# A change to a kernel

A Trainium2 kernel in Tile. Each change is traced through the code before it is run; then its result is given, and at the end why.

## The reference

~~~python
import jax
import jax.numpy as jnp
from jax import lax
import numpy as np
D_MODEL = 1024
BATCH = 1
SEQ = 1024
DEPTH = 1
DEC_BATCH = 8
DEC_SEQ = 4
PAST_LEN = 8192
PAGE_SIZE = 128
N_META = 16
CONV_WIDTH = 3
CONV_DIM = D_MODEL // 2
CONV_GROUPS = 8
RET_HEADS = 8
RET_HEAD_DIM = (D_MODEL // 2) // RET_HEADS
RET_DIM = RET_HEADS * RET_HEAD_DIM
MIX_DIM = CONV_DIM + RET_DIM
IN_COLS = 3 * CONV_DIM + 4 * RET_DIM
D_FF = -(-8 * D_MODEL // (3 * 256)) * 256
CHUNK = 128
ROPE_BASE = 10000.0
EPS = 1e-6
GN_EPS = 1e-5
kernel_name = 'hymba_conv_retnet_step'
def _log_gamma():
    return jnp.asarray(np.log1p(-(2.0 ** (-5.0 - np.arange(RET_HEADS)))), dtype=jnp.float32)
def _rmsnorm(x, g):
    xf = x.astype(jnp.float32)
    y = xf * lax.rsqrt(jnp.mean(xf * xf, axis=-1, keepdims=True) + EPS)
    return (y * g.astype(jnp.float32)).astype(x.dtype)
def _rope(t, pos):
    half = RET_HEAD_DIM // 2
    inv = ROPE_BASE ** (-jnp.arange(half, dtype=jnp.float32) / half)
    ang = pos[:, None] * inv[None, :]
    cos = jnp.cos(ang)[None, :, None, :]
    sin = jnp.sin(ang)[None, :, None, :]
    t1, t2 = t[..., :half], t[..., half:]
    return jnp.concatenate([t1 * cos - t2 * sin, t1 * sin + t2 * cos], axis=-1)
def _retention_block(S, q, k, v, log_gamma):
    L = q.shape[1]
    idx = jnp.arange(L, dtype=jnp.float32)
    diff = idx[:, None] - idx[None, :]
    decay = jnp.where(diff[None] >= 0,
                      jnp.exp(jnp.maximum(diff, 0.0)[None] * log_gamma[:, None, None]), 0.0)
    scores = jnp.einsum('nihd,njhd->nhij', q, k) * decay[None]
    intra = jnp.einsum('nhij,njhe->nihe', scores, v)
    q_decay = jnp.exp((idx + 1.0)[:, None] * log_gamma[None, :])
    cross = jnp.einsum('nihd,nhde->nihe', q * q_decay[None, :, :, None], S)
    k_decay = jnp.exp((L - 1.0 - idx)[:, None] * log_gamma[None, :])
    S_new = (jnp.exp(L * log_gamma)[None, :, None, None] * S
             + jnp.einsum('njhd,njhe->nhde', k * k_decay[None, :, :, None], v))
    return intra + cross, S_new
def _retention(q, k, v, S0, log_gamma):
    N, L, H, D = q.shape
    lead = L % CHUNK
    outs = []
    S = S0
    if lead:
        o, S = _retention_block(S, q[:, :lead], k[:, :lead], v[:, :lead], log_gamma)
        outs.append(o)
    n_chunks = (L - lead) // CHUNK
    if n_chunks:
        def split(t):
            return t[:, lead:].reshape(N, n_chunks, CHUNK, H, D).swapaxes(0, 1)
        def step(S_c, qkv):
            o_c, S_c = _retention_block(S_c, qkv[0], qkv[1], qkv[2], log_gamma)
            return S_c, o_c
        S, o = lax.scan(step, S, (split(q), split(k), split(v)))
        outs.append(o.swapaxes(0, 1).reshape(N, n_chunks * CHUNK, H, D))
    return jnp.concatenate(outs, axis=1), S
def _layer(x, pos, conv_buf, ret_state, log_gamma, norm1_g, w_in, w_conv, ret_norm_g, w_out,
           norm2_g, w_gate, w_up, w_down):
    N, L, _ = x.shape
    xn = _rmsnorm(x, norm1_g)
    z = xn @ w_in
    cuts = [CONV_DIM, 2 * CONV_DIM, 3 * CONV_DIM, 3 * CONV_DIM + RET_DIM,
            3 * CONV_DIM + 2 * RET_DIM, 3 * CONV_DIM + 3 * RET_DIM]
    b_gate, c_gate, h, q, k, v, g = jnp.split(z, cuts, axis=-1)
    u = c_gate * h
    ext = jnp.concatenate([conv_buf.astype(u.dtype), u], axis=1)
    conv = sum(w_conv[j] * ext[:, j:j + L] for j in range(CONV_WIDTH))
    conv_out = b_gate * conv
    new_conv_buf = ext[:, L:]
    qh = _rope(q.astype(jnp.float32).reshape(N, L, RET_HEADS, RET_HEAD_DIM), pos)
    kh = _rope(k.astype(jnp.float32).reshape(N, L, RET_HEADS, RET_HEAD_DIM), pos) * (RET_HEAD_DIM ** -0.5)
    vh = v.astype(jnp.float32).reshape(N, L, RET_HEADS, RET_HEAD_DIM)
    o, S_new = _retention(qh, kh, vh, ret_state.astype(jnp.float32), log_gamma)
    mu = jnp.mean(o, axis=-1, keepdims=True)
    var = jnp.mean(jnp.square(o - mu), axis=-1, keepdims=True)
    o = ((o - mu) * lax.rsqrt(var + GN_EPS)).reshape(N, L, RET_DIM) * ret_norm_g.astype(jnp.float32)
    ret_out = (jax.nn.silu(g.astype(jnp.float32)) * o).astype(x.dtype)
    x = x + jnp.concatenate([conv_out, ret_out], axis=-1) @ w_out
    xn = _rmsnorm(x, norm2_g)
    x = x + (jax.nn.silu(xn @ w_gate) * (xn @ w_up)) @ w_down
    return x, new_conv_buf, S_new.astype(x.dtype)
def setup_inputs(seed: int = 0) -> dict:
    key = jax.random.key(seed)
    ks = jax.random.split(key, 16)
    f32 = jnp.float32
    def nrm(k, shape, scale):
        return jax.random.normal(k, shape, f32) * scale
    return {
        'x_prompt': nrm(ks[0], (BATCH, SEQ, D_MODEL), 1.0),
        'x_sample': nrm(ks[1], (DEC_BATCH, DEC_SEQ, D_MODEL), 1.0),
        'state_conv': nrm(ks[2], (DEPTH, DEC_BATCH, CONV_WIDTH - 1, CONV_DIM), 1.0),
        'state_ret': nrm(ks[3], (DEPTH, DEC_BATCH, RET_HEADS, RET_HEAD_DIM, RET_HEAD_DIM), 1.0),
        'meta_tokens': nrm(ks[4], (N_META, D_MODEL), 1.0),
        'norm1_g': 1.0 + nrm(ks[5], (DEPTH, D_MODEL), 0.02),
        'w_in': nrm(ks[6], (DEPTH, D_MODEL, IN_COLS), D_MODEL ** -0.5),
        'w_conv': nrm(ks[7], (DEPTH, CONV_WIDTH, CONV_DIM), CONV_WIDTH ** -0.5),
        'ret_norm_g': 1.0 + nrm(ks[8], (DEPTH, RET_DIM), 0.02),
        'w_out': nrm(ks[9], (DEPTH, MIX_DIM, D_MODEL), MIX_DIM ** -0.5),
        'norm2_g': 1.0 + nrm(ks[10], (DEPTH, D_MODEL), 0.02),
        'w_gate': nrm(ks[11], (DEPTH, D_MODEL, D_FF), D_MODEL ** -0.5),
        'w_up': nrm(ks[12], (DEPTH, D_MODEL, D_FF), D_MODEL ** -0.5),
        'w_down': nrm(ks[13], (DEPTH, D_FF, D_MODEL), D_FF ** -0.5),
        'final_norm_g': 1.0 + nrm(ks[14], (D_MODEL,), 0.02),
    }
def reference(x_prompt, x_sample, state_conv, state_ret, meta_tokens, norm1_g, w_in, w_conv,
              ret_norm_g, w_out, norm2_g, w_gate, w_up, w_down, final_norm_g):
    log_gamma = _log_gamma()
    n_p = x_prompt.shape[0]
    meta = jnp.broadcast_to(meta_tokens.astype(x_prompt.dtype)[None], (n_p, N_META, D_MODEL))
    xp = jnp.concatenate([meta, x_prompt], axis=1)
    xs = x_sample
    pos_p = jnp.arange(xp.shape[1], dtype=jnp.float32)
    pos_s = PAST_LEN + jnp.arange(xs.shape[1], dtype=jnp.float32)
    conv_p, ret_p, conv_s, ret_s = [], [], [], []
    for l in range(DEPTH):
        params = (norm1_g[l], w_in[l], w_conv[l], ret_norm_g[l], w_out[l], norm2_g[l],
                  w_gate[l], w_up[l], w_down[l])
        zero_conv = jnp.zeros((n_p, CONV_WIDTH - 1, CONV_DIM), xp.dtype)
        zero_ret = jnp.zeros((n_p, RET_HEADS, RET_HEAD_DIM, RET_HEAD_DIM), jnp.float32)
        xp, cb_p, rs_p = _layer(xp, pos_p, zero_conv, zero_ret, log_gamma, *params)
        xs, cb_s, rs_s = _layer(xs, pos_s, state_conv[l], state_ret[l], log_gamma, *params)
        conv_p.append(cb_p)
        ret_p.append(rs_p)
        conv_s.append(cb_s)
        ret_s.append(rs_s)
    y_prompt = _rmsnorm(xp, final_norm_g)[:, N_META:]
    y_sample = _rmsnorm(xs, final_norm_g)
    return (y_prompt, y_sample, jnp.stack(conv_p), jnp.stack(ret_p), jnp.stack(conv_s), jnp.stack(ret_s))
_drawn_inputs = setup_inputs
def setup_inputs(seed=0):
    import zlib
    import numpy as np
    out = dict(_drawn_inputs(seed))
    spreads = {}
    factors = {'ret_norm_g': 8.0, 'norm2_g': 4.756, 'final_norm_g': 2.877}
    for name, (base, spread) in spreads.items():
        noise = np.random.default_rng([zlib.crc32(name.encode()), seed]).standard_normal(out[name].shape)
        drawn = base * np.exp(spread * noise) if base else spread * noise
        out[name] = jnp.asarray(drawn.astype(out[name].dtype))
    for name, factor in factors.items():
        out[name] = (out[name] * factor).astype(out[name].dtype)
    return out
~~~

## The kernel

This version passes the check below. Parts that the changes do not touch are left out, as marked.

~~~python
import contextlib
import numpy as np
import concourse.bass as bass
import concourse.bacc as bacc
import concourse.tile as tile
from concourse import mybir
from concourse.bass_utils import run_bass_kernel_spmd
from concourse.masks import make_identity
F32 = mybir.dt.float32
F32R = mybir.dt.float32r
AF = mybir.ActivationFunctionType
ALU = mybir.AluOpType
AX = mybir.AxisListType
P = 128
DM = 1024
SEQ = 1024
NS = 8
TS = 4
NSAMP = NS * TS
NMETA = 16
NTOK = SEQ + NSAMP
NALL = NTOK + NMETA
PAST = 8192
CW = 3
CD = 512
H = 8
HD = 64
NPAIR = H // 2
KT = DM // P
NFF = 22
EPS = 1e-6
GN_EPS = 1e-5
BASE = 10000.0
META = np.r_[12:16, 0:12]
SETS = 2
SW = 544
WALL = [544, 528]
WTOK = [544, 512]
OFF = [0, 544]
OOFF = [0, 544]
RB = 5 * P
HT = 528
SO = [0, 272]
PO = [240, 512]
NDP = 9
NPL = NFF - 2 * NDP
DBLOCKS = [(0, 2), (2, 4), (4, 6), (6, 9)]
C_CONV_B, C_CONV_C, C_CONV_H, C_Q, C_K, C_V, C_G = 0, 4, 8, 12, 16, 20, 24
def _tables():
    half = HD // 2
    inv = (BASE ** (-np.arange(half) / half)).astype(np.float32)
    pos = np.concatenate([
        NMETA + np.arange(SEQ // 2), np.tile(PAST + np.arange(TS), NS),
# ... lines 54 to 73 left out
    smask[:NSAMP] = scale * np.exp(-(t[:, None, None] + 1) * lg[None, :, None]) * (
        (t[None, None, :] >= t[:, None, None]) & (n[None, None, :] == n[:, None, None]))
    sgam = np.ones((P, H))
    sgam[:NSAMP] = np.exp((t + 1)[:, None] * lg[None, :])
    sgam2 = sgam * sgam / HD
# ... lines 79 to 94 left out
    offs, cols, at = {}, [], 0
    for k, a in parts.items():
        a = np.asarray(a, np.float32).reshape(P, -1)
        offs[k] = (at, a.shape[1])
        cols.append(a)
        at += a.shape[1]
    return (np.ascontiguousarray(cos_t), np.ascontiguousarray(sin_t),
            np.ascontiguousarray(np.concatenate(cols, axis=1)), offs)
def _build(nc, t, offs, ncols):
    with tile.TileContext(nc) as tc:
        _body(nc, tc, t, offs, ncols)
def _body(nc, tc, t, offs, ncols):
    PSUM = bass.MemoryType.PSUM
    V, S, G, T, D = nc.vector, nc.scalar, nc.gpsimd, nc.tensor, nc.sync
    HW = SW // 2
    with contextlib.ExitStack() as ctx:
        cst = ctx.enter_context(tc.tile_pool(name="cst", bufs=1))
        wts = ctx.enter_context(tc.tile_pool(name="wts", bufs=4))
        rows = ctx.enter_context(tc.tile_pool(name="rows", bufs=62))
        acc = ctx.enter_context(tc.tile_pool(name="acc", bufs=3, space=PSUM))
        aux = ctx.enter_context(tc.tile_pool(name="aux", bufs=2, space=PSUM))
        dram = ctx.enter_context(tc.tile_pool(name="dram", bufs=1, space=bass.MemoryType.DRAM))
        def ut(name, dt=F32):
            return rows.tile([P, SW], dt, tag="u", name=name)
        def v2(x, n):
            return x[:, :2 * n].rearrange("p (g n) -> p g n", g=2)
        ident = cst.tile([P, P], F32, name="ident")
        ones = cst.tile([P, P], F32, name="ones")
        V.memset(ones, 1.0)
        gains = cst.tile([P, 3 * KT + 4 + 4 * CW], F32, name="gains")
        g1 = gains[:, 0:KT]
        g2 = gains[:, KT:2 * KT]
        gf = gains[:, 2 * KT:3 * KT]
        rng = gains[:, 3 * KT:3 * KT + 4]
        wcv = gains[:, 3 * KT + 4:]
        def load_w(ap, n):
            raw = wts.tile([P, 512], F32, tag="wraw", name="wraw", bufs=5)
            D.dma_start(raw[:, :n], ap)
            return raw
        def split_u(raw, n):
            hi = wts.tile([P, 512], F32R, tag="whi", name="whi")
            S.activation(hi[:, :n], raw[:, :n], AF.Copy)
            lo = wts.tile([P, 512], F32R, tag="wlo", name="wlo")
            V.tensor_tensor(lo[:, :n], raw[:, :n], hi.bitcast(F32)[:, :n], ALU.subtract)
            return hi, lo
        def split_w(ap, n=1024):
            return [split_u(load_w(ap[:, o:min(n, o + 512)], min(512, n - o)), min(512, n - o))
                    for o in range(0, n, 512)]
        def split_x(src, n, name, gain=None):
            hi, lo = ut(name + "h", F32R), ut(name + "l", F32R)
            if gain is None:
                S.activation(hi[:, :n], src, AF.Copy)
                V.tensor_tensor(lo[:, :n], src, hi.bitcast(F32)[:, :n], ALU.subtract)
            else:
                S.activation(hi[:, :n], src, AF.Copy, scale=gain)
                V.scalar_tensor_tensor(lo[:, :n], src, gain, hi.bitcast(F32)[:, :n], ALU.mult, ALU.subtract)
            return hi, lo
        def bank(name):
            return acc.tile([P, 2, 512], F32, tag="acc", name=name)
        def mm_k(ps, w, k, xk, n, first, last, groups=(0, 1)):
            hi, lo = w[k // 4]
            sl = slice((k % 4) * P, (k % 4 + 1) * P)
            for i, (wt, part) in enumerate(((hi, 0), (hi, 1), (lo, 0))):
                for g in groups:
                    T.matmul(ps[:, g, :n], wt[:, sl], xk[part][:, g * n:(g + 1) * n],
                             start=(first and i == 0), stop=(last and i == 2))
        def proj(w, xs, n, name, fill=None):
            ps = bank(name)
            for k in range(len(xs)):
                mm_k(ps, w, k, xs[k], n, k == 0, k == len(xs) - 1)
                if fill is not None and k % 2 == 1:
                    next(fill, None)
            return ps[:, :, :n]
        def rsqrt(r, a, tmp):
            S.activation(tmp, a, AF.Sqrt)
            V.reciprocal(r, tmp)
            V.scalar_tensor_tensor(tmp, r, -0.5, r, ALU.mult, ALU.mult)
            V.tensor_tensor(tmp, tmp, a, ALU.mult)
            V.scalar_tensor_tensor(r, tmp, 1.5, r, ALU.add, ALU.mult)
        def rms_compact(sets, name):
            blocks = [(i, o, min(P, w - o)) for i, (_, w) in enumerate(sets) for o in range(0, w, P)]
            tot = len(blocks)
            ps = aux.tile([P, 512], F32, tag="aux", name=name + "p")
            a = cst.tile([P, 16], F32, tag="rms", name=name + "a", bufs=6)
            V.memset(a, 1.0)
            for q in range(len(sets[0][0])):
                for i, (c, o, n) in enumerate(blocks):
                    T.matmul(ps[:n, q * tot + i:q * tot + i + 1], sets[c][0][q][:, o:o + n], ones[:, 0:1],
                             start=True, stop=True)
                i = 0
                while i < tot:
                    j, n = i, blocks[i][2]
                    while j < tot and blocks[j][2] == n:
                        j += 1
                    if q == 0:
                        V.tensor_scalar(a[:n, i:j], ps[:n, i:j], 1.0 / DM, EPS, ALU.mult, ALU.add)
                    else:
                        V.scalar_tensor_tensor(a[:n, i:j], ps[:n, q * tot + i:q * tot + j], 1.0 / DM, a[:n, i:j],
                                               ALU.mult, ALU.add)
                    i = j
            r = cst.tile([P, 16], F32, tag="rms", name=name + "r", bufs=6)
            tmp = cst.tile([P, 16], F32, tag="rms", name=name + "t", bufs=6)
            rsqrt(r[:, :tot], a[:, :tot], tmp[:, :tot])
            return r, blocks
        def rms_rows(r, blocks, sets, name, dst):
            tot = len(blocks)
            pt = aux.tile([P, 512], F32, tag="aux", name=name + "q")
            T.transpose(pt[:tot, :P], r[:, :tot], ident)
            rt = cst.tile([16, P], F32, tag="rt", name=name + "rt", bufs=2)
            S.activation(rt[:tot], pt[:tot, :P], AF.Copy)
            dr = dram.tile([1, 16 * P], F32, name=name + "d")
            G.dma_start(dr[0, :tot * P].rearrange("(b p) -> b p", p=P), rt[:tot])
            for c in range(len(sets)):
                at = next(i for i, x in enumerate(blocks) if x[0] == c) * P
                for ap, o, w in dst[c]:
                    G.dma_start(ap, dr[0:1, at + o:at + o + w].broadcast_to([P, w]))
        def w_in(j):
            return split_w(t["w_in"][j])
        with contextlib.ExitStack() as mid_ctx:
            early_ctx = contextlib.ExitStack()
            early = early_ctx.enter_context(tc.tile_pool(name="early", bufs=1))
            xraw = [early.tile([P, NALL], F32, name=f"x{k}") for k in range(KT)]
            raws = [[x[:, OFF[s]:OFF[s] + WALL[s]] for s in range(SETS)] for x in xraw]
            def load_x(k, a=0, b=NALL):
                D.dma_start(xraw[k][:, a:b], t["x"][k * P:(k + 1) * P, a:b])
            def first_w(j):
                raw = [wts.tile([P, 512], F32, tag="wraw", name="wraw", bufs=5) for _ in range(2)]
                hi = [wts.tile([P, 512], F32R, tag="whi", name="whi") for _ in range(2)]
                lo = [wts.tile([P, 512], F32R, tag="wlo", name="wlo") for _ in range(2)]
                def load(a, b):
                    D.dma_start(raw[a // 4][:, (a % 4) * P:(a % 4 + b - a) * P], t["w_in"][j][:, a * P:b * P])
                def split(a, b):
                    sl = slice((a % 4) * P, (a % 4 + b - a) * P)
                    u = a // 4
                    S.activation(hi[u][:, sl], raw[u][:, sl], AF.Copy)
                    V.tensor_tensor(lo[u][:, sl], raw[u][:, sl], hi[u].bitcast(F32)[:, sl], ALU.subtract)
                return list(zip(hi, lo)), load, split
            wparts = ((0, 1), (1, 4), (4, 8))
            w0, l0, s0 = first_w(C_K)
            w1, l1, s1 = first_w(C_K + 1)
            l0(0, 1)
            load_x(0, 0, SW // 2)
            D.dma_start(gains, t["gains"])
            load_x(0, SW // 2, OFF[1])
            l1(0, 1)
            load_x(0, OFF[1], NALL)
            load_x(1)
            l0(1, 4)
            l1(1, 4)
            load_x(2)
            load_x(3)
            l0(4, 8)
            l1(4, 8)
            for k in range(4, KT):
                load_x(k)
            make_identity(nc, ident)
            xn = [[None] * KT for _ in range(SETS)]
            ss = [ut("ss") for _ in range(SETS)]
            first = [(w0, 0, bank("pk00")), (w0, 1, bank("pk01")), (w1, 0, bank("pk10"))]
            for k in range(KT):
                for a, b in wparts:
                    if k == a:
                        s0(a, b)
                        if a > 0:
                            s1(a, b)
                for s in range(SETS):
                    if k == 0 and s == 0:
                        h = SW // 2
                        hi, lo = ut("xnh", F32R), ut("xnl", F32R)
                        for c in (slice(0, h), slice(h, SW)):
                            S.activation(hi[:, c], raws[0][0][:, c], AF.Copy, scale=g1[:, 0:1])
                            V.scalar_tensor_tensor(lo[:, c], raws[0][0][:, c], g1[:, 0:1], hi.bitcast(F32)[:, c],
                                                   ALU.mult, ALU.subtract)
                        xn[0][0] = (hi, lo)
                        s1(0, 1)
                        continue
                    xn[s][k] = split_x(raws[k][s], WALL[s], "xn", g1[:, k:k + 1])
                for w, s, ps in first:
                    mm_k(ps, w, k, xn[s][k], WALL[s] // 2, k == 0, k == KT - 1)
            def stage(ps, s):
                n = WALL[s] // 2
                st = ut("stg")
                S.activation(v2(st, n), ps, AF.Copy)
                return v2(st, n)
# ... lines 279 to 282 left out
            for k in range(KT):
                for s in range(SETS):
                    n = WALL[s]
                    if k == 0:
                        S.activation(ss[s][:, :n], raws[k][s], AF.Square)
                    else:
                        S.activation(raws[k][s], raws[k][s], AF.Square)
                        V.tensor_tensor(ss[s][:, :n], ss[s][:, :n], raws[k][s], ALU.add)
            def rotate(ps, n):
                rot = ut("rot")
                for qd in range(4):
                    sw = qd ^ 1
                    S.activation(v2(rot[qd * 32:(qd + 1) * 32], n), ps[sw * 32:(sw + 1) * 32], AF.Copy)
                return rot
# ... lines 297 to 300 left out
            nsets = [([ss[s]], WALL[s]) for s in range(SETS)]
            rc, blocks = rms_compact(nsets, "n1")
            rstd = [ut("rstd") for _ in range(SETS)]
            w = w_in(C_K + 3)
            for s in range(SETS):
                staged.append(stage(proj(w, xn[s], nall[s], "pk3"), s))
                if s == 0:
                    rms_rows(rc, blocks, nsets, "n1", [[(rstd[s][:, :WALL[s]], 0, WALL[s])] for s in range(SETS)])
            cosr, sinr = [], []
            for s in range(SETS):
# ... lines 311 to 320 left out
            mid = mid_ctx.enter_context(tc.tile_pool(name="mid", bufs=1))
            tab = mid.tile([P, ncols], F32, name="tab")
            G.dma_start(tab, t["tab"])
            def tb(name):
                o, n = offs[name]
                return tab[:, o:o + n]
            def rope(ps, s, n, name):
                rot = rotate(ps, n)
                o = ut(name)
                V.tensor_tensor(v2(o, n), ps, v2(cosr[s], n), ALU.mult)
                V.tensor_tensor(rot[:, :2 * n], rot[:, :2 * n], sinr[s][:, :2 * n], ALU.mult)
                V.tensor_tensor(o[:, :2 * n], o[:, :2 * n], rot[:, :2 * n], ALU.add)
                return o
            kT = []
            vt = [mid.tile([P, 4, 512], F32, name=f"v{s}") for s in range(SETS)]
            vs = mid.tile([NSAMP, 512], F32, name="vs")
            vm = mid.tile([NMETA, 512], F32, name="vm")
            def v_rows(vT, j, s):
                pt = aux.tile([P, 4, P], F32, tag="aux", name="pvt")
                for b in range(4):
                    T.transpose(pt[:, b, :], vT[:, b * P:(b + 1) * P], ident)
                S.activation(vt[s][:, :, j * P:(j + 1) * P], pt, AF.Copy)
                ex, ne = (vs, NSAMP) if s == 0 else (vm, NMETA)
                pe = aux.tile([P, P], F32, tag="aux", name="pve")
                T.transpose(pe[:ne], vT[:, 512:512 + ne], ident)
                S.activation(ex[:, j * P:(j + 1) * P], pe[:ne], AF.Copy)
# ... lines 347 to 365 left out
            SC = slice(512, 544)
            state = mid.tile([P, NPAIR, P], F32, name="state")
            G.memset(state, 0.0)
            def group_norm(po, np_, gname, g2name):
                mu = mid.tile([P, H], F32, tag="gn", name="mu", bufs=8)
                V.tensor_reduce(mu[:np_], po[:np_], AX.X, ALU.add)
                V.tensor_scalar(mu[:np_], mu[:np_], -1.0 / HD, None, ALU.mult)
                d = mid.tile([P, H, HD], F32, tag="gd", name="d", bufs=2)
                V.tensor_tensor(d[:np_], po[:np_], mu[:np_].unsqueeze(2).broadcast_to([np_, H, HD]), ALU.add)
                sq = mid.tile([P, H, HD], F32, tag="gs", name="sq", bufs=1)
                S.activation(sq[:np_], d[:np_], AF.Square)
                a = mid.tile([P, H], F32, tag="gn", name="va", bufs=8)
                V.tensor_reduce(a[:np_], sq[:np_], AX.X, ALU.add)
                V.tensor_tensor(a[:np_], a[:np_], tb(g2name)[:np_], ALU.mult)
                V.tensor_scalar(a[:np_], a[:np_], GN_EPS, None, ALU.add)
                r = mid.tile([P, H], F32, tag="gn", name="gr", bufs=8)
                tmp = mid.tile([P, H], F32, tag="gn", name="gt", bufs=8)
# ... lines 383 to 386 left out
            def finish_norm(d, np_, dst):
                pt = aux.tile([P, 4, P], F32, tag="aux", name="pot")
                df = d.rearrange("p h e -> p (h e)")
                for j in range(4):
                    T.transpose(pt[:, j, :np_], df[:np_, j * P:(j + 1) * P], ident[:np_, :np_])
                for j in range(4):
                    S.activation(dst(j), pt[:, j, :np_], AF.Copy)
            def meta_and_samples():
                pk = aux.tile([P, 512], F32, tag="aux", name="pkm")
                for j in range(4):
                    T.transpose(pk[:NMETA, j * P:(j + 1) * P], kT[j][1][:, 512:528], ident)
                kmd = mid.tile([P, H, HD], F32, tag="kd", name="kmd", bufs=2)
# ... lines 399 to 401 left out
                ps = aux.tile([P, NPAIR, P], F32, tag="aux", name="ps0")
                kf = kmd.rearrange("p h d -> p (h d)")
                for j in range(4):
                    T.matmul(ps[:, j, :], kf[:NMETA, j * P:(j + 1) * P], vm[:, j * P:(j + 1) * P],
                             start=True, stop=True)
                for hh in range(2):
                    sl = slice(hh * HD, (hh + 1) * HD)
                    V.tensor_copy(state[sl, :, sl], ps[sl, :, sl])
                pk = aux.tile([P, 512], F32, tag="aux", name="pks")
# ... lines 411 to 415 left out
                for p in range(2):
                    kk = mid.tile([P, H, HD], F32, tag="kd", name=f"kdx{p}", bufs=2)
# ... lines 418 to 429 left out
                psc = [aux.tile([P, NPAIR, NSAMP], F32, tag="aux", name="pss") for _ in range(2)]
                for j in range(4):
                    for hh in range(2):
                        sl = slice(hh * HD, (hh + 1) * HD)
                        T.matmul(psc[hh][:NSAMP, j, :], kT[j][0][sl, SC], qT[j][0][sl, SC], start=True, stop=True)
                for hh in range(2):
                    pm = mid.tile([P, NPAIR, NSAMP], F32, tag="p", name="pms", bufs=2)
# ... lines 437 to 448 left out
                for hh in range(2):
                    x = mid.tile([P, NS // 2, NPAIR, NSAMP], F32, tag="gd", name="qx", bufs=2)
                    for p in range(2):
                        sl = slice(p * HD, (p + 1) * HD)
                        src = qs if hh == p else qw
                        V.tensor_tensor(x[sl], src[sl].unsqueeze(1).broadcast_to([HD, NS // 2, NPAIR, NSAMP]),
                                        qsel[sl].unsqueeze(2).broadcast_to([HD, NS // 2, NPAIR, NSAMP]), ALU.mult)
                    qx.append(x)
                yield
                po = aux.tile([P, H, HD], F32, tag="aux", name="pos")
                for h in range(H):
# ... lines 460 to 462 left out
                    T.matmul(po[:NSAMP, h, :], pms[h % 2][:NSAMP, h // 2, :], vs[:, h * HD:(h + 1) * HD],
                             start=False, stop=True)
                    if h == 3:
                        yield
                yield
                d = group_norm(po, NSAMP, "sgam", "sgam2")
                for h2 in range(4):
                    pn = aux.tile([P, 2, 256], F32, tag="aux", name="psn")
                    for a in range(2):
# ... lines 472 to 475 left out
                        for n2 in range(4):
                            V.tensor_scalar(kv[:NSAMP, P + n2 * HD:P + (n2 + 1) * HD], vs[:, h * HD:(h + 1) * HD],
                                            tb("nsel")[:NSAMP, n2:n2 + 1], None, ALU.mult)
                        T.matmul(pn[:, a, :], kv[:NSAMP, :P], kv[:NSAMP, P:P + 256], start=True, stop=True)
                    for a in range(2):
                        h = 2 * h2 + a
                        V.scalar_tensor_tensor(sst[h], sst[h], tb("g4")[:, h:h + 1], pn[:, a, :], ALU.mult, ALU.add)
                        G.dma_start(t["o_sret"][h], sst[h])
                    yield
                finish_norm(d, NSAMP, lambda j: qT[j][0][:, SC])
                yield
            def retention():
                mk = tb("mask").rearrange("p (h i) -> p h i", h=H)
                prev = None
                for r in range(SEQ // P):
                    c, b = r // 4, r % 4
                    cols = slice(b * P, (b + 1) * P)
                    psc = [aux.tile([P, 4, P], F32, tag="aux", name="psc") for _ in range(2)]
                    for j in range(4):
                        for hh in range(2):
                            sl = slice(hh * HD, (hh + 1) * HD)
                            T.matmul(psc[hh][:, j, :], kT[j][c][sl, cols], qT[j][c][sl, cols], start=True, stop=True)
                    pms = []
                    for hh in range(2):
                        pm = mid.tile([P, 4, P], F32, tag="p", name="pm", bufs=2)
# ... lines 501 to 503 left out
                    pk = aux.tile([P, H, HD], F32, tag="aux", name="pk")
                    for j in range(4):
                        T.transpose(pk.rearrange("p h d -> p (h d)")[:, j * P:(j + 1) * P], kT[j][c][:, cols], ident)
                    kd = mid.tile([P, H, HD], F32, tag="kd", name="kd", bufs=2)
                    V.tensor_tensor(kd, pk, tb("kdec").unsqueeze(2).broadcast_to([P, H, HD]), ALU.mult)
                    yield
                    po = aux.tile([P, H, HD], F32, tag="aux", name="po")
                    pof = po.rearrange("p h e -> p (h e)")
                    for j in range(4):
                        T.matmul(pof[:, j * P:(j + 1) * P], qT[j][c][:, cols], state[:, j, :], start=True, stop=False)
                        for hh in range(2):
                            h = 2 * j + hh
# ... lines 516 to 521 left out
                    pst = aux.tile([P, NPAIR, P], F32, tag="aux", name="pst")
                    for j in range(4):
                        T.matmul(pst[:, j, :], kdf[:, j * P:(j + 1) * P], vt[c][:, b, j * P:(j + 1) * P],
                                 start=True, stop=True)
                    V.tensor_tensor(state, state, tb("g128").unsqueeze(2).broadcast_to([P, NPAIR, P]), ALU.mult)
                    for hh in range(2):
                        sl = slice(hh * HD, (hh + 1) * HD)
                        V.tensor_tensor(state[sl, :, sl], state[sl, :, sl], pst[sl, :, sl], ALU.add)
                    d = group_norm(po, P, "gam", "gam2")
                    yield
# ... lines 532 to 539 left out
            cst_out = mid.tile([P, 4, 2 + 2 * NS], F32, name="cst_out")
            stc = mid.tile([P, 4, 2 * NS], F32, name="stc")
            G.dma_start(stc, t["sconv"])
            def attention():
                yield from meta_and_samples()
                yield from retention()
            fill = attention()
            WCH = [544, 516]
            nch = [w // 2 for w in WCH]
            def conv(f):
# ... lines 550 to 560 left out
                for s in range(SETS):
                    ps = proj(w, xn[s], nch[s], "ph", fill)
                    u = mid.tile([P, 2 + SW], F32, tag="cu", name="cu", bufs=2)
# ... lines 564 to 567 left out
                sx = mid.tile([P, NS, 2 + TS], F32, tag="sx", name="sx", bufs=1)
# ... lines 569 to 573 left out
                for s in range(SETS):
                    x = ut("cv")
                    S.activation(x[:, :512], us[s][:, 0:512], AF.Copy, scale=wcv[:, 3 * f:3 * f + 1])
                    for i in (1, 2):
                        V.scalar_tensor_tensor(x[:, :512], us[s][:, i:i + 512], wcv[:, 3 * f + i:3 * f + i + 1],
                                               x[:, :512], ALU.mult, ALU.add)
                    if s == 0:
                        cs = x[:, SC].rearrange("p (n t) -> p n t", n=NS)
                        S.activation(cs, sx[:, :, 0:4], AF.Copy, scale=wcv[:, 3 * f:3 * f + 1])
                        for i in (1, 2):
                            V.scalar_tensor_tensor(cs, sx[:, :, i:i + 4], wcv[:, 3 * f + i:3 * f + i + 1], cs,
                                                   ALU.mult, ALU.add)
                    V.tensor_tensor(x[:, :WTOK[s]], x[:, :WTOK[s]], rstd[s][:, :WTOK[s]], ALU.mult)
                    cv.append(x)
# ... lines 588 to 600 left out
        late = late_ctx.enter_context(tc.tile_pool(name="late", bufs=1))
        def gg(name):
            return late.tile([P, SW], F32, tag="gg", name=name, bufs=9)
        def tt(name):
            return late.tile([P, HW], F32, tag="tt", name=name, bufs=4)
# ... lines 606 to 619 left out
        x1d = dram.tile([KT, 2, P, HT], F32, name="x1d")
        hd = dram.tile([NDP, 7, 2, P, HT], F32, name="hd")
        hp = dram.tile([NPL, 2, 2, P, HT], F32, name="hp")
        rstd2 = [late.tile([P, HT], F32, tag="r2", name="rstd2", bufs=2) for _ in range(2)]
        comb = [[None] * 4 for _ in range(SETS)]
        def build(s, src, name):
            n = ntok[s]
            x = rows.tile([P, 2, HW], F32R, tag="u", name=name)
            S.activation(x[:, 0, :n], src, AF.Copy)
            V.tensor_tensor(x[:, 1, :n], src, x.bitcast(F32)[:, 0, :n], ALU.subtract)
            return x
        sums2 = []
        def norm2(s):
            n = ntok[s]
            st = [([sums2[s]], WTOK[s])]
            r, bl = rms_compact(st, f"n2{s}")
            yield
            rms_rows(r, bl, st, f"n2{s}",
                     [[(rstd2[g][:, SO[s]:SO[s] + n], g * n, n) for g in range(2)]])
            yield
        for s in range(SETS):
            n = ntok[s]
            ss2 = late.tile([P, SW], F32, tag="rr", name="ss2", bufs=2)
            half = None
            for m in range(KT):
                x = gg("x1")
                D.dma_start(x[:, :2 * n], t["x"][m * P:(m + 1) * P, OFF[s]:OFF[s] + 2 * n])
                ps = proj(split_w(t["w_out"][m]), mix[s], n, "po")
                if s == 1 and m in (1, 2):
                    if m == 1:
                        n2g = norm2(0)
                    next(n2g)
                V.tensor_tensor(v2(x, n), ps, v2(x, n), ALU.add)
                for g in range(2):
                    G.dma_start(x1d[m, g, :, SO[s]:SO[s] + n], x[:, g * n:(g + 1) * n])
                xg = gg("xg")
                S.activation(xg[:, :2 * n], x[:, :2 * n], AF.Copy, scale=g2[:, m:m + 1])
                if m % 2 == 0:
# ... lines 658 to 661 left out
                    half = xg
                else:
                    c["b21"] = build(s, xg[:, :n], "b21")
                    t2, t3, t4 = tt("t2"), tt("t3"), tt("t4")
# ... lines 666 to 673 left out
                if m == 0:
                    S.activation(ss2[:, :2 * n], x[:, :2 * n], AF.Square)
                else:
                    q = gg("sq")
                    S.activation(q[:, :2 * n], x[:, :2 * n], AF.Square)
                    V.tensor_tensor(ss2[:, :2 * n], ss2[:, :2 * n], q[:, :2 * n], ALU.add)
            sums2.append(ss2)
        def cols(ps):
            return ps.rearrange("p a b -> p (a b)")[:, PO[0]:PO[0] + HT]
        def strassen(pool, a11, a21, a22, a12, n, kt, rhs, name, on):
            def total(nm, a, b):
                x = pool.tile([P, 512], F32, tag="ws", name=nm, bufs=4 if n > 384 else 2)
                V.tensor_tensor(x[:, :n], a[:, :n], b[:, :n], ALU.add)
                return x
            y, z, u = bank(name + "y"), bank(name + "z"), bank(name + "w")
            def product(ps, w, key, first):
                hi, lo = split_u(w, n)
                for s in range(SETS):
                    out = ps.rearrange("p a b -> p (a b)")[:, PO[s]:PO[s] + ntok[s]]
                    for k in range(kt):
                        sl = slice(k * P, (k + 1) * P)
                        for i, (wt, part) in enumerate(((hi, 0), (hi, 1), (lo, 0))):
                            T.matmul(out, wt[:, sl], rhs(s, k, key, part), start=(first and k == 0 and i == 0),
                                     stop=(k == kt - 1 and i == 2), skip_group_check=not first)
            product(y, a11, "b11", True)
            on("y1", cols(y))
            s3 = total("s3", a11, a21)
            product(z, s3, "t3", True)
            on("z1", cols(z))
            s1 = total("s1", a21, a22)
            s2 = total("s2", s1, a11)
            product(y, s2, "t2", False)
            on("y2", cols(y))
            product(u, a12, "b21", True)
            on("w1", cols(u))
            product(y, s1, "t1", False)
# ... lines 710 to 715 left out
        def to_hd(dst, src, name):
            hi, lo = ut(name + "h", F32R), ut(name + "l", F32R)
            S.activation(hi[:, :HT], src, AF.Copy)
            V.tensor_tensor(lo[:, :HT], src, hi.bitcast(F32)[:, :HT], ALU.subtract)
            G.dma_start(dst[0], hi.bitcast(F32)[:, :HT])
            G.dma_start(dst[1], lo.bitcast(F32)[:, :HT])
        def td(name):
            return late.tile([P, HT], F32, tag="td", name=name, bufs=3)
# ... lines 724 to 747 left out
        def spill_plain(i, b0, b1):
            for g, b in enumerate((b0, b1)):
                to_hd(hp[i, g], b[:, :HT], "h")
                yield
        def up_rhs(s, k, key, part):
            return comb[s][k][key][:, part, :ntok[s]]
        KEYS = ("b11", "t3", "t2", "b21", "t1", "t4", "b22")
        def pull(src, name, dt=F32R):
            x = ut(name, dt)
            D.dma_start(x.bitcast(F32)[:, :HT], src)
            return x
        parts = {}
        def pull_block(b):
            p0, p1 = DBLOCKS[b]
            hs = parts[b] = {}
            for i, key in enumerate(KEYS):
                hs[key] = []
                for p in range(p0, p1):
                    hs[key].append([])
                    for part in range(2):
                        hs[key][-1].append(pull(hd[p, i, part], "h" + key))
                        yield
        def pull_plain():
            hs = parts["plain"] = []
            for i in range(NPL):
                hs.append([])
                for g in range(2):
                    hs[-1].append([])
                    for part in range(2):
                        hs[-1][-1].append(pull(hp[i, g, part], "hp"))
                        yield
        def advance(gen, n):
            for _ in range(n):
                next(gen, None)
# ... lines 782 to 786 left out
        for f in range(NFF):
# ... lines 788 to 799 left out
            def on(step, ps):
# ... lines 801 to 804 left out
                elif step == "y2":
                    S.activation(up[0][:, :HT], ps, AF.Copy)
                elif step == "w1":
                    V.tensor_tensor(gt[0][:, :HT], ps, gt[0][:, :HT], ALU.add)
                elif step == "y3":
                    V.tensor_tensor(up[1][:, :HT], ps, up[1][:, :HT], ALU.add)
                elif step == "z2":
                    V.tensor_tensor(up[0][:, :HT], ps, up[0][:, :HT], ALU.add)
                else:
                    V.tensor_tensor(gt[1][:, :HT], ps, rstd2[1], ALU.mult)
                if f == 0 and step in ("y2", "w1"):
                    next(n2g)
                next(pending, None)
                advance(ahead, 4)
            strassen(late, a11, a21, a22, a12, 512, 4, up_rhs, "b", on)
            for g in range(2):
                x, y = gt[g][:, :HT], up[g][:, :HT]
                if g == 0:
                    V.tensor_tensor(x, x, rstd2[0], ALU.mult)
                S.activation(x, x, AF.Silu)
                V.tensor_tensor(y, y, rstd2[g], ALU.mult)
                V.scalar_tensor_tensor(y, y, -1.0, x, ALU.mult, ALU.mult)
            for _ in pending:
                pass
            if f >= 2 * NDP:
                pending = spill_plain(f - 2 * NDP, *up)
            elif f % 2 == 0:
                held = up
            else:
                pending = spill(f // 2, *held, *up)
        for _ in pending:
            pass
        late_ctx.close()
        fin = ctx.enter_context(tc.tile_pool(name="fin", bufs=1))
        def tf(name):
            return fin.tile([P, HW], F32, tag="tt", name=name, bufs=5)
        for bi, (p0, p1) in enumerate(DBLOCKS):
            nk = p1 - p0
            for _ in ahead:
                pass
            hs = parts[bi]
            if bi + 1 < len(DBLOCKS):
                ahead = pull_block(bi + 1)
                step_n = (DBLOCKS[bi + 1][1] - DBLOCKS[bi + 1][0] + 1) // 2
            else:
                ahead, step_n = pull_plain(), 1
            def dn_rhs(s, k, key, part):
                return hs[key][k][part][:, SO[s]:SO[s] + ntok[s]]
            for m in range(0, KT, 2):
                w = nk * P
                at = 2 * p0 * P
                a11, a21 = (load_w(t["w_down"][m + i][:, at:at + w], w) for i in range(2))
                a22, a12 = (load_w(t["w_down"][m + i][:, at + w:at + 2 * w], w) for i in (1, 0))
                if bi == 0 and m > 0:
                    for i in range(2):
                        for g in range(2):
                            x1[m + i][g] = fin.tile([P, HT], F32, name=f"x1_{m + i}_{g}")
                            D.dma_start(x1[m + i][g], x1d[m + i, g])
                def on(step, ps):
                    i, g = {"y1": (0, 0), "z1": (1, 1), "y2": (1, 0), "w1": (0, 0), "y3": (1, 1), "z2": (1, 0),
                            "y4": (0, 1)}[step]
                    x = x1[m + i][g]
                    V.tensor_tensor(x, x, ps, ALU.subtract if i else ALU.add)
                    advance(ahead, step_n)
                strassen(fin, a11, a21, a22, a12, w, nk, dn_rhs, "d", on)
        for _ in ahead:
            pass
        hs = parts["plain"]
        wd = []
        for m in range(KT):
            raw = load_w(t["w_down"][m][:, 2 * NDP * P:], 512)
            wd.append(split_x(raw, 512, "wd"))
        yo = t["o_y"].rearrange("(m p) n -> p m n", p=P)
        def finish(s, g, ss3, q):
            n = ntok[s]
            oc = slice(OOFF[s] + g * n, OOFF[s] + (g + 1) * n)
            r, blocks = rms_compact([([ss3, q], n)], "n3")
            yield
            pb = aux.tile([P, 512], F32, tag="aux", name="n3b")
            for i, (_, o, w) in enumerate(blocks):
                T.matmul(pb[:, o:o + w], r[:w, i:i + 1].broadcast_to([w, P]), ident[:w, :w], start=True, stop=True)
            for m in range(0, KT, 2):
                yt = fin.tile([P, SW], F32, tag="yt", name="yt", bufs=2)
                y2 = v2(yt, n)
                for i in range(2):
                    V.tensor_tensor(y2[:, i, :], x1[m + i][g][:, SO[s]:SO[s] + n], pb[:, :n], ALU.mult)
                D.dma_start(yo[:, m:m + 2, oc], y2)
                yield
        tail = iter(())
        for s in range(SETS):
            for g in range(2):
                n = ntok[s]
                ss3 = tf("ss3")
                for m in range(KT):
                    ps = bank("pd3")
                    hi, lo = wd[m]
                    for k in range(NPL):
                        sl = slice(k * P, (k + 1) * P)
                        for i, (wt, part) in enumerate(((hi, 0), (hi, 1), (lo, 0))):
                            T.matmul(ps[:, 0, :n], wt[:, sl], hs[k][g][part][:, SO[s]:SO[s] + n],
                                     start=(k == 0 and i == 0), stop=(k == NPL - 1 and i == 2))
                    if 1 <= m <= 6:
                        next(tail, None)
                    x = x1[m][g][:, SO[s]:SO[s] + n]
                    V.tensor_tensor(x, ps[:, 0, :n], x, ALU.add)
                    if m == 0:
                        S.activation(ss3[:, :n], x, AF.Square)
                    else:
                        q = tf("sq3")
                        S.activation(q[:, :n], x, AF.Square)
                        if m < KT - 1:
                            V.tensor_tensor(ss3[:, :n], ss3[:, :n], q[:, :n], ALU.add)
                    S.activation(x, x, AF.Copy, scale=gf[:, m:m + 1])
                tail = finish(s, g, ss3, q)
        for _ in tail:
            pass
def _host(inp):
    f = {k: np.asarray(v) for k, v in inp.items()}
    a = {}
    xp = f["x_prompt"].reshape(SEQ, DM)
    a["x"] = np.ascontiguousarray(np.concatenate(
        [xp[:SEQ // 2], f["x_sample"].reshape(NSAMP, DM), xp[SEQ // 2:], f["meta_tokens"][META]], axis=0).T)
    def tiles(w, n):
        return np.ascontiguousarray(
            w.reshape(w.shape[0] // P, P, n, P).transpose(2, 1, 0, 3).reshape(n, P, w.shape[0]))
    a["w_in"] = tiles(f["w_in"][0], 28)
    a["w_out"] = tiles(f["w_out"][0], KT)
    order = [0, 2, 4, 6, 1, 3, 5, 7]
    for name in ("w_gate", "w_up"):
        w = f[name][0].reshape(KT, P, NFF * P)[order].reshape(DM, NFF * P)
        a[name] = tiles(w, NFF)
    order = [2 * p + i for p0, p1 in DBLOCKS for i in range(2) for p in range(p0, p1)] + list(range(2 * NDP, NFF))
    a["w_down"] = tiles(f["w_down"][0].reshape(NFF, P, DM)[order].reshape(NFF * P, DM), KT)
    def cols(v):
        return v.reshape(-1, P).T
    a["gains"] = np.ascontiguousarray(np.concatenate(
        [cols(f["norm1_g"][0]), cols(f["norm2_g"][0]), cols(f["final_norm_g"]), cols(f["ret_norm_g"][0]),
         f["w_conv"][0].reshape(CW, 4, P).transpose(2, 1, 0).reshape(P, 4 * CW)], axis=1))
    a["sconv"] = np.ascontiguousarray(
        f["state_conv"][0].reshape(NS, 2, 4, P).transpose(3, 2, 0, 1).reshape(P, 4, 2 * NS))
    a["sret"] = np.ascontiguousarray(
        f["state_ret"][0].reshape(NS // 2, 2, H, HD, HD).transpose(2, 1, 3, 0, 4).reshape(H, P, 4 * HD))
    return a
def _trace(arrays, offs, ncols):
    nc = bacc.Bacc("TRN2", target_bir_lowering=False, num_devices=1)
    t = {k: nc.dram_tensor(k, v.shape, F32, kind="ExternalInput").ap() for k, v in arrays.items()}
    for name, shape in (("o_y", (DM, NTOK)), ("o_sconv", (P, 4, 2 + 2 * NS)), ("o_pret", (2, HD, NPAIR, HD)),
                        ("o_sret", (H, P, 4 * HD))):
        t[name] = nc.dram_tensor(name, shape, F32, kind="ExternalOutput").ap()
    _build(nc, t, offs, ncols)
    return nc
def kernel(**inputs):
    arrays = _host(inputs)
    arrays["cos"], arrays["sin"], arrays["tab"], offs = _tables()
    nc = _trace(arrays, offs, arrays["tab"].shape[1])
    res = run_bass_kernel_spmd(nc, [arrays], core_ids=[0]).results[0]
    y = np.asarray(res["o_y"])
    h = SEQ // 2
    yp = np.concatenate([y[:, :h].T, y[:, h + NSAMP:].T], axis=0).reshape(1, SEQ, DM)
    ys = np.ascontiguousarray(y[:, h:h + NSAMP].T).reshape(NS, TS, DM)
    sc = np.asarray(res["o_sconv"]).transpose(1, 0, 2).reshape(CD, 2 + 2 * NS)
    scp = np.ascontiguousarray(sc[:, :2].T).reshape(1, 1, 2, CD)
    scs = np.ascontiguousarray(sc[:, 2:].reshape(CD, NS, 2).transpose(1, 2, 0)).reshape(1, NS, 2, CD)
    pr = np.asarray(res["o_pret"]).transpose(2, 0, 1, 3)
    prp = np.ascontiguousarray(pr).reshape(1, 1, H, HD, HD)
# ... lines 970 to 973 left out
~~~

## The check

Each version is built for the chip and then run in the instruction-level simulator with its race detector on. The run must end, and the outputs must be finite and agree with the reference within bounds. A version can fail by a data race, a semaphore race, a deadlock, NaN or inf, wrong values, a read of memory that it has not written, or a refusal by the build. The simulator fills memory that was never written with NaN and refuses most reads of bytes that still belong to an earlier tile. Tile gives a tile its slot at its first write; tiles of one tag take their slots in the order in which the code first writes them, while other ready work may be reordered; a deadlock over slots is found when the kernel is built. The race detector takes semaphore waits and drains, with what follows from them, as order. Queue order serves between TensorE's matmuls and transposes, except in the row-tile case below; on another engine it does not order a compute instruction's write after an earlier compute instruction's read, whatever the distance. It also counts as data races, when nothing orders them, two engines on one PSUM bank and 32-partition quadrant, reads included; two matmuls from different row tiles of one tiling mode into one bank and quadrant; and two Pool instructions in which different Q7 cores both read or both write the same 16 partitions, the cores being counted from each operand's start partition. A wait on an engine's compute instruction covers its earlier compute instructions. Most reads of SBUF or PSUM bytes last written under another tensor's name are refused, padding included.

## Change 1, to the kernel above

~~~diff
--- before.py
+++ after.py
@@ -177,21 +177,18 @@
             ps = aux.tile([P, 512], F32, tag="aux", name=name + "p")
             a = cst.tile([P, 16], F32, tag="rms", name=name + "a", bufs=6)
             V.memset(a, 1.0)
-            for q in range(len(sets[0][0])):
+            nq = len(sets[0][0])
+            for q in range(nq):
                 for i, (c, o, n) in enumerate(blocks):
-                    T.matmul(ps[:n, q * tot + i:q * tot + i + 1], sets[c][0][q][:, o:o + n], ones[:, 0:1],
-                             start=True, stop=True)
-                i = 0
-                while i < tot:
-                    j, n = i, blocks[i][2]
-                    while j < tot and blocks[j][2] == n:
-                        j += 1
-                    if q == 0:
-                        V.tensor_scalar(a[:n, i:j], ps[:n, i:j], 1.0 / DM, EPS, ALU.mult, ALU.add)
-                    else:
-                        V.scalar_tensor_tensor(a[:n, i:j], ps[:n, q * tot + i:q * tot + j], 1.0 / DM, a[:n, i:j],
-                                               ALU.mult, ALU.add)
-                    i = j
+                    T.matmul(ps[:n, i:i + 1], sets[c][0][q][:, o:o + n], ones[:, 0:1],
+                             start=(q == 0), stop=(q == nq - 1), skip_group_check=nq > 1)
+            i = 0
+            while i < tot:
+                j, n = i, blocks[i][2]
+                while j < tot and blocks[j][2] == n:
+                    j += 1
+                V.tensor_scalar(a[:n, i:j], ps[:n, i:j], 1.0 / DM, EPS, ALU.mult, ALU.add)
+                i = j
             r = cst.tile([P, 16], F32, tag="rms", name=name + "r", bufs=6)
             tmp = cst.tile([P, 16], F32, tag="rms", name=name + "t", bufs=6)
             rsqrt(r[:, :tot], a[:, :tot], tmp[:, :tot])
@@ -884,7 +881,7 @@
             for i, (_, o, w) in enumerate(blocks):
                 T.matmul(pb[:, o:o + w], r[:w, i:i + 1].broadcast_to([w, P]), ident[:w, :w], start=True, stop=True)
             for m in range(0, KT, 2):
-                yt = fin.tile([P, SW], F32, tag="yt", name="yt", bufs=2)
+                yt = fin.tile([P, SW], F32, tag="yt", name="yt", bufs=4)
                 y2 = v2(yt, n)
                 for i in range(2):
                     V.tensor_tensor(y2[:, i, :], x1[m + i][g][:, SO[s]:SO[s] + n], pb[:, :n], ALU.mult)
~~~

### Trace

1. The diff, in order.
 a. `rms_compact`, name: `nq = len(sets[0][0])` replaces the inline length. No memory is touched.
 b. `rms_compact`, matmuls: the output column goes from `q * tot + i` to `i`. The flags go from start and stop always true to `start=(q == 0), stop=(q == nq - 1), skip_group_check=nq > 1`. This touches the `aux` bank behind `ps`.
 c. `rms_compact`, evacuation: the grouping loop moves out of the `q` loop. Only `V.tensor_scalar` from `ps[:n, i:j]` into `a` (tag "rms") remains, and the `scalar_tensor_tensor` add for q > 0 is removed.
 d. `finish`: tag "yt" goes from `bufs=2` to `bufs=4` in the pool `fin`.

2. Callers of `rms_compact`. For "n1", `nsets = [([ss[s]], WALL[s]) ...]`, so nq = 1. For "n2", `st = [([sums2[s]], WTOK[s])]`, so nq = 1. For "n3", `[([ss3, q], n)]`, so nq = 2. With nq = 1 every matmul has start=True, stop=True and skip_group_check=False at column i, and one `tensor_scalar` is made per run of equal widths. The old code did the same at q = 0. For n1 the widths are 128 four times and 32, then 128 four times and 16, giving tot = 10. Columns 0 to 9 are written and read with the same row counts. These callers are unaltered.

3. Operands for n3. `ss3` is written by `S.activation(ss3[:, :n], x, AF.Square)` at m = 0 and added to for m = 1..6 (`if m < KT - 1`). `q` is the square made at m = 7. Both are F32 SBUF tiles of tag "tt", and both are written before the generator first advances. The first `next(tail, None)` for a given tail comes at m = 1 of the following group. By then the next `ss3` and one `sq3` have taken slots of the five; `next` precedes that trip's own `sq3`. The old code read the same tiles at the same point, so slot pressure is unaltered.

4. Widths for n3. `HT` = 528, `SO = [0, 272]` and `WTOK = [544, 512]` agree with `ntok` = [272, 256], though its own line is not printed. For s = 0 the blocks are (o 0, n 128), (o 128, n 128), (o 256, n 16), with tot = 3. For s = 1 they are two blocks of 128, with tot = 2.

5. Question: does the sum over q form inside PSUM? The issue order for s = 1 is
 - q=0, i=0: column 0, start=True
 - q=0, i=1: column 1, start=True
 - q=1, i=0: column 0, start=False
 - q=1, i=1: column 1, start=False.
 The Trainium skill's PSUM page states that a first-of-group matmul clears the written bits of the whole 2 KiB bank on the quadrants it writes, and that a later matmul without the flag overwrites where the bit is clear. By hand:
 - After the first matmul, column 0 is set in quadrants 0 to 3 and holds the ss3 sums of tokens 0..127.
 - The second clears all bits of the bank in quadrants 0 to 3 and sets column 1. Column 0 keeps its data, but its bit is clear.
 - The third (column 0, no start) meets a clear bit, so it overwrites. Column 0 now holds only the sum of `q`, the squares of feature tile 7.
 - The fourth (column 1, bit set) accumulates, so column 1 is right.
 Tokens 0..127 of the group lose feature tiles 0 to 6, that is, 896 of the 1024 squares.

6. The same for s = 0, with three blocks. Column 1's start clears column 0 in all quadrants. Column 2 has n = 16, so it writes partitions 0..15, which is quadrant 0 only. It clears column 1's bit there and sets column 2's. At q = 1, column 0 is overwritten on 128 partitions. Column 1 is overwritten on partitions 0..31 and accumulates on 32..127. Column 2 accumulates. In this group 160 of 272 tokens are wrong.

7. Question: could something restore the bits or stop the run earlier? `V.memset(a, 1.0)` is in SBUF, and VectorE writes never change the bits in any case. TensorE runs its matmuls in program order, so another schedule does not help: the starts of all blocks precede every q = 1 matmul. `skip_group_check` is true for every n3 matmul, start included, and the passing `strassen` already uses that keyword (`skip_group_check=not first`) to add onto columns whose first product has already had its stop. On the printed lines the overlap of open groups is therefore not refused by that check.

8. Is the result finite? The overwritten column holds a sum of squares over 128 features, which is non-negative. `a` becomes that sum / 1024 + EPS, which is positive, and the rows that are not read keep 1.0 from the memset. `rsqrt` stays finite. With squares spread roughly evenly, `a` is about one eighth of its right value, so r is about 2.8 times too large. `pb` broadcasts r, and `V.tensor_tensor(y2[:, i, :], x1..., pb[:, :n], ALU.mult)` scales the output by it. No NaN arises; `o_y` is far off.

9. Evacuation order. Each `tensor_scalar` reads `ps[:n, i:j]` after all of n3's matmuls. Tile tracks reads after writes on `ps`, a single tile of `aux`, so the removed q = 0 read leaves no wait missing. For s = 0 the runs are columns 0:2 with n = 128 and 2:3 with n = 16, and every element read was written. PSUM engine overlap is also guarded by bank dependencies. No race arises here.

10. Space for "yt". SW * 4 = 2176 bytes, and two more slots add 4352 bytes. In the last phase:
 - rows 62 * 2176 = 134912
 - wts 5 * 2048 + 8 * 2048 = 26624
 - cst 512 + 512 + 160 + 384 + 1024 = 2592
 - fin: tt 5 * 1088 = 5440, ws 2 * 2048 = 4096, x1 12 * 2112 = 25344, yt 4 * 2176 = 8704, together 43584.
 The total is 207712 bytes against about 212992. The `late` phase in passing code shows gg 19584, tt 4352, r2 4224, rr 4352, ws 8192 and td 6336, together 47040, for a total of 211168. The x1 tiles for m = 0, 1 come from unprinted lines. A separate persistent allocation of 4 * 2112 = 8448 would already overflow beside `late`, and `fin` is not open until after the `f` loop, so they sit in existing slots. `fin` at 43584 stays below the 47040 of `late` in the same space, so the growth fits.

11. Behaviour of four "yt" slots: each is written by two VectorE ops and read by one DMA on `D`. More slots only loosen the release wait, and no read relies on rotation. The parts of `strassen` and `spill` left out do not bear on this.

12. Weighing. The nq = 1 calls, the evacuation and the "yt" growth are sound. The n3 accumulation interleaves groups of one bank with a start flag each, so all but the last-started columns lose their q = 0 part on the quadrants cleared. This is certain on every schedule, raises no error and gives finite values. The forecast is that the run ends and the comparison of y_prompt and y_sample fails.

Verdict before the run: it gives wrong values (chance of passing: 2 in 100).

### Result

The version gave wrong values.

~~~text
output 0 (1, 1024, 1024): relative error 1.391e+00 (under 2e-2 is asked for); farthest at (0, 773, 654): 38.7028923034668 for 12.547061920166016
output 1 (8, 4, 1024): relative error 1.578e-06 (under 2e-2 is asked for); farthest at (4, 2, 106): -0.6329723596572876 for -0.632992148399353
output 2 (1, 1, 2, 512): relative error 6.111e-07 (under 2e-2 is asked for); farthest at (0, 0, 0, 169): -1.0558931827545166 for -1.0558974742889404
output 3 (1, 1, 8, 64, 64): relative error 5.910e-07 (under 2e-2 is asked for); farthest at (0, 0, 7, 17, 56): -5.205750465393066 for -5.205739974975586
output 4 (1, 8, 2, 512): relative error 6.067e-07 (under 2e-2 is asked for); farthest at (0, 3, 0, 10): 4.866842269897461 for 4.866847515106201
output 5 (1, 8, 8, 64, 64): relative error 1.599e-07 (under 2e-2 is asked for); farthest at (0, 5, 5, 57, 52): -0.559809684753418 for -0.5598080158233643
~~~

## Trying a fix

Steps 5 and 6 found it. Output 0's farthest row 773 is offset 5 of the last group (s=1, g=1), in the overwritten block: 38.70 for 12.55. Output 1 passes because samples occupy offsets 240..271 of s=0, g=1: the accumulating quadrant 3 of block 1, and block 2.

~~~diff
--- before.py
+++ after.py
@@ -179,8 +179,8 @@
             V.memset(a, 1.0)
             nq = len(sets[0][0])
-            for q in range(nq):
-                for i, (c, o, n) in enumerate(blocks):
+            for i, (c, o, n) in enumerate(blocks):
+                for q in range(nq):
                     T.matmul(ps[:n, i:i + 1], sets[c][0][q][:, o:o + n], ones[:, 0:1],
-                             start=(q == 0), stop=(q == nq - 1), skip_group_check=nq > 1)
+                             start=(q == 0), stop=(q == nq - 1))
             i = 0
             while i < tot:
~~~

Each column now receives both its matmuls before the next column's start clears the bank's bits, and closed columns keep their data. The retention `pof` groups already follow that order in one bank. Matmul counts, tiles and the single evacuation stay as in the failing version, and the group check is active again. The remaining risk is a reorder of the matmuls between blocks, which is unlikely given queue order. The "yt" growth has already run without a refusal. Chance of passing: 96 in 100.

The patched version passed the check.

The run confirms the whole patched version in the simulator; it was not run on a chip. The patch cures the fault and keeps the PSUM accumulation, the single evacuation and four "yt" slots. It gives up issuing later blocks' `ss3` matmuls ahead of block 0's matmul on `q`. The forecast's appeal to `pof` rests partly on left-out lines. No other printed place needs mending.

## Why change 1 failed

The rule is in the Trainium skill's PSUM page: a `start` matmul clears the written bits, not the data, of its whole bank on the quadrants it writes, and a later matmul without `start` overwrites where the bit is clear. Before the change each partial had its own column with `start=True, stop=True`, so nothing was added in PSUM. The skill reports the clearing as measured on trn2, without an error, so a chip would also give wrong values (not run).

The trace in hindsight. The forecast of wrong values was right, by the true cause; steps 5 and 6 decided it.

Step 12 is false: "the comparison of y_prompt and y_sample fails". Output 1 was within its bound. By step 6's own quadrants, no sample row is overwritten.

Step 3 is false: "the next `ss3` and one `sq3` have taken slots". At m = 0 only `ss3` is written, and `next` at m = 1 precedes the first `sq3`.

Step 10's sums recount correctly to 207712 and 211168. Its placing of the first x1 tiles "in existing slots" is an inference over left-out lines. That the failing version ran settles the space doubt for four "yt" slots and step 7's doubt about the group check. The patched version keeps `bufs=4` and passes without `skip_group_check` in `rms_compact`.

To carry over. When partial sums move from separate PSUM columns into accumulation across an outer loop, list the `start` matmuls per bank and quadrant in issue order: any start between another column's start and its later non-start matmul discards that column's partial sum. Map the surviving quadrants to tokens before saying which outputs fail.
